# A change to a kernel

A Trainium2 kernel in raw Bass. Each change is traced through the code before it is run; then its result is given, and at the end why.

## The inputs

From the reference program:

~~~python
D_MODEL = 1024
BATCH = 1
SEQ = 512
DEPTH = 1
DEC_BATCH = 1
DEC_SEQ = 1024
PAST_LEN = 128
D_RNN = 1280
N_LRU_BLOCKS = 8
LRU_BLOCK = D_RNN // N_LRU_BLOCKS
LRU_C = 8.0
LRU_CONV_W = 4
LRU_CONV_PAD = (2, 1)
HEAD_DIM = 128
N_HEADS = D_MODEL // HEAD_DIM
N_KV_HEADS = 2
GROUP = N_HEADS // N_KV_HEADS
WINDOW = 128
BLOCK = 128
N_BUCKETS = 32
MAX_DISTANCE = 128
Q_DIM = N_HEADS * HEAD_DIM
KV_DIM = N_KV_HEADS * HEAD_DIM
D_FF = 3 * D_MODEL
FFN_CONV_W = 3
FFN_CONV_PAD = (1, 1)
ALPHA = (2.0 * DEPTH) ** 0.25
BETA = (8.0 * DEPTH) ** -0.25
LN_EPS = 1e-5
NEG_INF = -1e30
SPLIT_SIZES = (D_RNN, D_RNN, Q_DIM, KV_DIM, KV_DIM, D_MODEL, D_MODEL)
SPLIT_IDX = tuple(sum(SPLIT_SIZES[:i + 1]) for i in range(len(SPLIT_SIZES) - 1))
D_IN = sum(SPLIT_SIZES)
V_OFF = 2 * D_RNN + Q_DIM + KV_DIM
kernel_name = "hybrid_rglru_swa_encoder"
~~~

The reference program's inputs, by name, type and shape:

~~~text
x_prompt: float32 [1, 512, 1024]
x_sample: float32 [1, 1024, 1024]
rel_table: float32 [32, 8]
w_in: float32 [1, 1024, 6144]
b_in: float32 [1, 6144]
w_lru_conv: float32 [1, 4, 1280]
b_lru_conv: float32 [1, 1280]
w_rg_a: float32 [1, 2, 8, 160, 160]
b_rg_a: float32 [1, 2, 8, 160]
w_rg_x: float32 [1, 2, 8, 160, 160]
b_rg_x: float32 [1, 2, 8, 160]
lru_lambda: float32 [1, 2, 1280]
w_lru_out: float32 [1, 1280, 1024]
attn_sink: float32 [1, 8]
w_attn_out: float32 [1, 1024, 1024]
w_o: float32 [1, 1024, 1024]
b_o: float32 [1, 1024]
ln1_g: float32 [1, 1024]
ln1_b: float32 [1, 1024]
w_up: float32 [1, 1024, 6144]
b_up: float32 [1, 6144]
w_ffn_conv: float32 [1, 3, 6144]
b_ffn_conv: float32 [1, 6144]
w_down: float32 [1, 3072, 1024]
b_down: float32 [1, 1024]
ln2_g: float32 [1, 1024]
ln2_b: float32 [1, 1024]
~~~

## The kernel

This version passes the check below. Parts that the changes do not touch are left out, as marked.

~~~python
import math
from contextlib import ExitStack, contextmanager
import numpy as np
import concourse.bass as bass
from concourse import mybir
F32 = mybir.dt.float32
F32R = mybir.dt.float32r
ALU = mybir.AluOpType
ACT = mybir.ActivationFunctionType
P = 128
D_MODEL = 1024
KD = D_MODEL // P
# ... lines 13 to 15 left out
REST = BLOCK_CH - P
HALF = P // REST
# ... lines 18 to 20 left out
GROUP = HEADS // KV
D_FF = 3 * D_MODEL
FT = D_FF // P
FG = 4
NG = FT // FG
CH = 512
SLAB = RT * P
GATEW = BLOCK_CH * 4
BAND = 3 * P
# ... lines 30 to 32 left out
EPS = 1e-5
NEG = -1e30
SEQS = (1024, 512)
NAMES = ("x_sample", "x_prompt")
TMAX = max(SEQS)
# ... lines 38 to 46 left out
EARLY = 4
# ... lines 48 to 63 left out
SLOT = UP_SLOT + DOWN_SLOT
# ... lines 65 to 90 left out
def build(nc, A, out):
    ctx = ExitStack()
    with ctx:
# ... lines 94 to 106 left out
        small = place("small", [P, 240])
        raw = [place(f"raw{i}", [P, SLAB]) for i in range(2)]
# ... lines 109 to 112 left out
        gs = place("gs", [96, GATEW], F32R)
# ... lines 114 to 130 left out
        X = [wide, narrow]
# ... lines 132 to 138 left out
        sig = [place(f"sig{i}", [P, TMAX]) for i in range(4)]
# ... lines 140 to 142 left out
        sig_rest = place("sig_rest", [P, TMAX])
# ... lines 144 to 160 left out
        bias = place("bias", [P, GROUP, BAND])
# ... lines 162 to 180 left out
        acc = place("acc", [P, TMAX // P, D_MODEL])
        at_h = spot[0]
        HH = place("HH", [P, FG, TMAX], F32R)
        HL = place("HL", [P, FG, TMAX], F32R)
        at_v = spot[0]
        v_raw = place("v_raw", [P, TMAX + 2])
# ... lines 187 to 192 stand in the diff
        part(at_v)
        g2 = place("g2", [P, D_MODEL])
        part(at_v + 2 * TMAX * 4)
        b2 = place("b2", [P, D_MODEL])
        part(at_h + 3 * TMAX * 4)
        g1_row = place("g1_row", [P, D_MODEL])
# ... lines 199 to 212 left out
        ps = ctx.enter_context(nc.psum_tensor("ps", [P, 8, CH], F32))
# ... lines 214 to 223 left out
        z_dram = [scratch(f"z_dram{q}", (KD, P, T)) for q, T in enumerate(SEQS)]
        def sem(name):
            return ctx.enter_context(nc.semaphore(name))
        class PerSeq:
            every = []
            def __init__(self, name):
                self.sem = sem(name)
# ... lines 231 to 236 stand in the diff
        w_saved = [sem(f"w_saved{i}") for i in range(5)]
        wo_saved = sem("wo_saved")
        gs_saved = sem("gs_saved")
        w_landed = [sem(f"w_landed{i}") for i in range(13)]
        split_done = sem("split_done")
        pool_step = sem("pool_step")
        slab_done = sem("slab_done")
        consts_in = sem("consts_in")
        consts_ready = sem("consts_ready")
        rel_mm = sem("rel_mm")
        rel_evac = sem("rel_evac")
        rel_stored = sem("rel_stored")
        exp_lam = sem("exp_lam")
        dve_step = sem("dve_step")
        act_step = sem("act_step")
        phase_end = sem("phase_end")
        x_landed = [sem(f"x_landed{i}") for i in range(KD // 2)]
# ... lines 254 to 275 stand in the diff
        qkv_split = PerSeq("qkv_split")
        bias_in = PerSeq("bias_in")
        v_turned = PerSeq("v_turned")
# ... lines 279 to 297 left out
        prod_taken = PerSeq("prod_taken")
        mix_split = PerSeq("mix_split")
# ... lines 300 to 311 left out
        up_evac = PerSeq("up_evac")
        conv_done = PerSeq("conv_done")
        gelu_done = PerSeq("gelu_done")
        h_split = PerSeq("h_split")
# ... lines 316 to 322 stand in the diff
        def ln_stat(t):
            return small[:, sm + 8 * t:sm + 8 * t + 8]
# ... lines 325 to 327 left out
        class Order:
            def __init__(self, eng, s):
                self.eng, self.sem, self.count, self.turns = eng, s, 0, 0
            def __call__(self, ins):
                self.count += 1
                ins.then_inc(self.sem, 1)
                self.eng.wait_ge(self.sem, self.turns + self.count)
            @contextmanager
            def loop(self, n, per):
                before = self.count
                with self.eng.Fori(0, n) as i:
# ... lines 339 to 342 left out
                self.count = before + n * per
        def end_phase(eng, number, wait=True):
# ... lines 345 to 357 stand in the diff
            return 2 * T <= TMAX
        def side(buf, jj, T):
            at = (jj % 2) * T if is_short(T) else 0
            return buf[:, at:at + T]
        def side_user(h, jj, T):
            back = 2 if is_short(T) else 1
            k = HALF * h + jj - back
            return None if k < 0 else 5 * (k // HALF) + k % HALF
        REST_TILE = HALF
# ... lines 367 to 378 left out
        def feature_tile(h, jj):
            return BLOCKS + h if jj == REST_TILE else HALF * h + jj
        def behind_gates(h, jj):
            at = slab_at[("gates", h, jj)] + 1
            out = []
            while at < len(order_lru) and order_lru[at][0] != "gates":
                out.append(order_lru[at])
# ... lines 386 to 402 stand in the diff
        def square(d, T):
            if is_short(T):
                return sq[:, d * T:(d + 1) * T]
            return (sq, sig_rest)[d][:, 0:T]
        def store_y(eng, q, T, h, jj):
            tile, number = feature_tile(h, jj), 5 * h + jj
            eng.wait_ge(y_ready[q], number + 2)
            eng.dma_start(yh_dram[q][tile, :, :], tau[number % 2][1][:, 0:T]).then_inc(y_stored[q], 16)
            eng.dma_start(yl_dram[q][tile, :, :], tau[number % 2][0][:, 0:T]).then_inc(y_stored[q], 16)
        with nc.Block() as block:
            @block.sync
            def _(sp):
                def load(s, slot, src, width=D_MODEL):
                    sp.wait_ge(split_done, s + 1)
                    sp.dma_start(raw[slot][:, 0:width], src).then_inc(raw_in[slot], 16)
                def save(s, slot, width=D_MODEL):
                    sp.wait_ge(split_done, s + 3)
                    sp.dma_start(w_split[s, :, :, 0:width], slabs[0][slot][:, :, 0:width].bitcast(F32)).then_inc(
                        w_saved[slot] if slot < 5 else wo_saved, 16)
                def fetch(free, s, slot, width=D_MODEL):
                    sp.wait_ge(slab_done, free)
# ... lines 424 to 432 stand in the diff
                    if jj:
                        store_y(sp, q, T, h, jj - 1)
                T = SEQS[0]
                width_of = [GATEW if e[0] == "gates" else D_MODEL for e in order_lru]
                for n, (kind, h, jj) in enumerate(order_lru):
                    if kind == "gates":
                        load(n, n % 2, A["w_gate"][HALF * h + jj, :, :], GATEW)
                        sp.dma_start(gs_raw[:, :], A["w_gate_rest"][HALF * h + jj, :, :]).then_inc(stack_in, 16)
                    else:
                        load(n, n % 2, A["w_" + kind][feature_tile(h, jj), :, :])
                    if n >= 2:
                        save(n - 2, n % 2, width_of[n - 2])
                        if order_lru[n - 2][0] == "gates":
                            blk = HALF * order_lru[n - 2][1] + order_lru[n - 2][2]
                            sp.dma_start(gs_dram[blk, :, :], gs[:, :].bitcast(F32)).then_inc(gs_saved, 16)
# ... lines 448 to 450 left out
                def two_at_a_time(phase, array, width, width_ahead):
                    s0 = first_slab(0, phase)
                    for k in range(2):
                        load(s0 + k, k, array[k, :, :], width)
                        save(s0 + k - 2, k, width_ahead)
                        if phase == "attn" and order_lru[s0 + k - 2][0] == "gates":
                            sp.dma_start(gs_dram[blk, :, :], gs[:, :].bitcast(F32)).then_inc(gs_saved, 16)
# ... lines 458 to 525 left out
            def _(pool):
# ... lines 527 to 546 left out
                if True:
# ... lines 548 to 567 left out
                    for k in range(KD):
# ... lines 569 to 577 left out
                        pool.tensor_tensor(tail, raw[k % 2][:, 0:D_MODEL], head.bitcast(F32), ALU.subtract).then_inc(split_done, 1)
                        pool.wait_ge(split_done, s0 + k + 3)
                    s0 = first_slab(q, "mlp")
                    def split_mlp(s, n, landed, free, saves):
# ... lines 582 to 586 left out
                        pool.sem_inc(split_begun, 1)
                        order(pool.tensor_scalar(half(0, slot, 0)[:, 0:D_MODEL], raw[n % 2][:, 0:D_MODEL], 1.0, 1.0, ALU.mult, ALU.mult))
                        pool.tensor_tensor(half(0, slot, 1)[:, 0:D_MODEL], raw[n % 2][:, 0:D_MODEL],
                                           half(0, slot, 0)[:, 0:D_MODEL].bitcast(F32), ALU.subtract).then_inc(split_done, 1)
# ... lines 591 to 600 left out
                    with order.loop(NG - 1, 12) as i:
                        for n in range(12):
                            s = s0 + 12 + 12 * i + n
                            split_mlp(s, n, 16 * ((s0 + 12) // 2 + 6 * i + n // 2 + 1), s + 3 - slot_user(n),
                                      use(0, "mlp", n, i + 1) - 1)
                q, T = 1, SEQS[1]
                for k in range(KD):
                    x_q, head, tail = (z[:, k, 0:T] for z in (x_in[q], *X[q]))
# ... lines 609 to 614 stand in the diff
                def bank(group, c):
                    return ps[:, 2 * group + c, :]
                def product(group, T, nk, lhs, rhs, ready=None):
                    last = None
                    for k in range(nk):
                        if ready:
                            ready(k)
                        for n, (wl, xl) in enumerate(((0, 0), (0, 1), (1, 0))):
                            for c in chunks(T):
                                last = nc.tensor.matmul(bank(group, c), lhs(wl, k), rhs(xl, k, c),
# ... lines 625 to 633 left out
                def x_rhs(t, k, c):
                    return X[q][t][:, k, c * CH:(c + 1) * CH]
                def project(group, T, phase, n, nk=KD, rhs=x_rhs, ready=None, g=0):
# ... lines 637 to 644 stand in the diff
                            nc.tensor.matmul(ps[:, hd, :], rel_tab[:, hd * P:(hd + 1) * P], onehot[:, :],
                                             start=True, stop=True).then_inc(rel_mm, 1)
                        pe.wait_ge(rel_evac, HEADS)
                    s0 = first_slab(q, "lru")
                    def proj(e, ready=None):
                        p, n = proj_at[e], slab_at[e]
                        pe.wait_ge(proj_evac[q], p + 1)
                        project(p % 2, T, "lru", n, ready=ready)
                    def gates(h, jj):
                        n = slab_at[("gates", h, jj)]
                        blk = HALF * h + jj
                        slab_in(q, "lru", n)
                        if q:
                            pe.wait_ge(stack_in, 16 * (BLOCKS + blk + 1))
# ... lines 659 to 674 stand in the diff
                        if e[0] == "gates":
                            gates(e[1], e[2])
                        elif e == order_lru[0]:
                            proj(e, lambda k: pe.wait_ge(x_split, KD * q + k + 1))
                        else:
                            proj(e)
                    for m in range(EARLY):
# ... lines 682 to 690 stand in the diff
                    for kv in range(KV):
                        for n in range(EARLY if kv == 0 else 0, 6):
                            g = 6 * kv + n
# ... lines 694 to 707 left out
                        for t in range(nb):
                            last = nc.tensor.transpose(ps[:, 4 + t // 4, (t % 4) * P:(t % 4 + 1) * P],
                                                       qkv[(6 * kv + 5) % 2][:, t * P:(t + 1) * P], ident[:, :])
                        last.then_inc(v_turned[q], 1)
                        pe.wait_ge(qkv_split[q], 5 * (kv + 1))
                        pe.wait_ge(v_split[q], kv + 1)
                        def scores(n, heads):
                            lo, hi = max(0, n - 1), min(nb, n + 2)
                            blk = kv * nb + n
                            for hd in heads:
                                if GROUP * blk + hd >= 2:
                                    pe.wait_ge(scores_out[q], GROUP * blk + hd - 1)
                                for i, (a, b) in enumerate(((QH, KH), (QH, KL), (QL, KH))):
                                    last = nc.tensor.matmul(ps[:, hd % 2, 0:(hi - lo) * P], a[:, hd, n * P:(n + 1) * P],
                                                            b[:, lo * P:hi * P], start=(i == 0), stop=(i == 2))
                                last.then_inc(scores_full[q], 1)
                        def mixture_gates(n, side):
# ... lines 725 to 732 left out
                            for k in range(KD):
                                for i, (wl, xl) in enumerate(((0, 0), (0, 1), (1, 0))):
                                    last = nc.tensor.matmul(ps[:, 2 + side, :],
# ... lines 736 to 740 left out
                        def turn(n):
# ... lines 742 to 745 left out
                            for i in range(hi - lo):
                                if n:
                                    pe.wait_ge(pt_split[q], before)
                                for hd in range(GROUP):
                                    last = nc.tensor.transpose(ps[:, 4 + i, hd * P:(hd + 1) * P],
                                                               probs[blk % 2][:, hd, i * P:(i + 1) * P], ident[:, :])
                                last.then_inc(probs_turned[q], 1)
                        def mix_values(n):
# ... lines 754 to 758 left out
                            for i in range(hi - lo):
                                pe.wait_ge(pt_split[q], before + i + 1)
                                for j, (a, b) in enumerate(((VH, PTH), (VH, PTL), (VL, PTH))):
                                    last = nc.tensor.matmul(ps[:, 7, :], a[:, lo + i, :], b[:, i, :],
# ... lines 763 to 818 left out
                    for tt in range(nt // 2, nt):
# ... lines 820 to 824 left out
                        for k in range(KD):
                            last = mixed_out(tt, k)
# ... lines 827 to 841 left out
                    def up_half(n, side):
# ... lines 843 to 846 left out
                        for k in range(KD):
# ... lines 848 to 852 left out
                            for i, (wl, xl) in enumerate(((0, 0), (0, 1), (1, 0))):
                                last = nc.tensor.matmul(dst, half(q, SLOT[n], wl)[:, k * P:(k + 1) * P],
# ... lines 855 to 857 left out
                    def down_part(g, tt, kk):
# ... lines 859 to 861 left out
                        for n, (wl, xl) in enumerate(((0, 0), (0, 1), (1, 0))):
                            for f in range(2):
                                last = nc.tensor.matmul(ps[:, 2 * pair + f, :], (HH, HL)[xl][:, kk, tt * P:(tt + 1) * P],
# ... lines 865 to 867 left out
                    def down(g, first):
                        for kk in range(FG):
                            for tt in range(first):
# ... lines 871 to 875 left out
                                last = down_part(g, tt, kk)
                                if tt == nt - 1:
                                    last.then_inc(slab_done, 1)
                                elif kk == FG - 1:
                                    last.then_inc(down_full[q], 1)
                        for tt in range(first, nt):
                            if tt >= 4:
                                pe.wait_ge(down_added[q], nt * g + tt - 2)
                            elif tt >= 2:
                                pe.wait_ge(up_evac[q], 8 * g + 7 + tt)
                            for kk in range(FG):
                                last = down_part(g, tt, kk)
                                if tt == nt - 1:
                                    last.then_inc(slab_done, 1)
                                elif kk == FG - 1:
                                    last.then_inc(down_full[q], 1)
# ... lines 892 to 904 left out
                    for n in range(2 * FG):
                        up(NG - 1, n)
                    down(NG - 1, nt // 4 + 1)
                    if q + 1 < len(SEQS):
                        q += 1
                        for n in range(AHEAD):
                            pe.wait_ge(down_added[q - 1], nt * NG + n)
# ... lines 912 to 924 stand in the diff
                                      A[f"xT{q}"][2 * i:2 * i + 2, :, :].rearrange("k p t -> p k t")).then_inc(x_landed[i], 16)
                def head_of_x(q, k):
                    act.wait_ge(x_landed[k // 2], 16 * (q + 1))
                    A1(X[q][0][:, k, 0:SEQS[q]], x_in[q][:, k, 0:SEQS[q]], ACT.Copy).then_inc(x_head_done, 1)
                act.dma_start(cols[:, :], A["cols"]).then_inc(consts_in, 16)
                act.dma_start(ident[:, :], A["ident"]).then_inc(consts_in, 16)
# ... lines 931 to 940 stand in the diff
                        for hd in range(HEADS):
                            act.wait_ge(rel_mm, hd + 1)
                            A1(rel_row[:, hd, :], ps[:, hd, :], ACT.Copy).then_inc(rel_evac, 1)
# ... lines 944 to 946 left out
                        A1(lam_t[1], lam_t[0], ACT.Exp, scale=-1.0).then_inc(exp_lam, 1)
                        for k in range(KD):
# ... lines 949 to 955 stand in the diff
                        A1(dst, psum(n % 2, T), func, bias=b).then_inc(proj_evac[q], 1)
                    def take_channels(h, jj):
                        e, k = ("u", h, jj), HALF * h + jj
                        tile, number = feature_tile(h, jj), channel_at[(h, jj)]
                        if number:
# ... lines 961 to 966 stand in the diff
                        elif k >= 2:
                            act.wait_ge(input_gated[q], 5 * ((k - 2) // HALF) + (k - 2) % HALF + 1)
                        A1((ur if jj == REST_TILE else u[jj % 2])[:, 0:T], u_raw[:, 0:T], ACT.Identity, scale=col("conv_w", tile),
                           bias=col("conv_b", tile)).then_inc(conv_begun[q], 1)
                    def take_gelu(h, jj):
                        last = 5 * (h - 1) + HALF if jj == REST_TILE else side_user(h, jj, T)
                        if last is not None and last >= 0:
                            act.wait_ge(y_ready[q], last + 2)
# ... lines 975 to 978 left out
                    def decays(h, jj, r):
                        n, tile = 5 * h + jj, feature_tile(h, jj)
                        for d in range(2):
                            act.wait_ge(y_stored[q], 32 * n)
                            A1(tau[n % 2][d][:, 0:T], r[d], ACT.Tanh, scale=decay_n[:, bass.ds(d * RT + tile, 1)]).then_inc(decay_done[q], 1)
                        for d in range(2):
                            act.wait_ge(decay_done[q], 6 * n + d + 1)
                            A1(r[d], r[d], ACT.Exp, scale=decay_p[:, bass.ds(d * RT + tile, 1)]).then_inc(decay_done[q], 1)
                        for d in range(2):
                            act.wait_ge(decay_done[q], 6 * n + d + 3)
                            if d and jj < REST_TILE and not is_short(T):
                                act.wait_ge(rest_moved[q], 64 * (HALF * h + jj + 2))
                            A1(square(d, T), r[d], ACT.Square).then_inc(decay_done[q], 1)
                    def roots(h, jj):
                        n = 5 * h + jj
                        for d in range(2):
                            act.wait_ge(q_ready[q], 2 * n + d + 1)
# ... lines 996 to 1003 stand in the diff
                        for jj in range(HALF):
                            blk = HALF * h + jj
                            last = side_user(h, jj, T)
                            for m in range(4):
# ... lines 1008 to 1018 stand in the diff
                            decays(h, jj, [side(r, jj, T) for r in sig[0:2]])
                            if jj == HALF - 1:
                                store_y(act, q, T, h, jj - 1)
                            if h and jj == 0:
                                store_y(act, q, T, 0, REST_TILE)
                            roots(h, jj)
                            if jj < HALF - 1:
                                for e in behind_gates(h, jj):
                                    take(*e)
                        take("g", h, HALF - 1)
                        act.wait_ge(rest_moved[q], 64 * (HALF * h + HALF + 1))
# ... lines 1030 to 1033 left out
                        store_y(act, q, T, h, HALF - 1)
                        if h == 0:
                            take("u", 1, 1)
                            stack_rests(act, q, T, 1, 0)
# ... lines 1038 to 1043 stand in the diff
                    def mix_gate(m, slab, src):
                        act.wait_ge(slab_done, slab + 3)
                        if m >= 2:
                            act.wait_ge(mix_stored[m % 2][q], 16 * (m // 2))
                        A1(mix_out[m % 2][:, 0:T], src, ACT.Identity, bias=col("b_mix", m)).then_inc(mix_taken[q], 1)
# ... lines 1049 to 1051 left out
                    for kv in range(KV):
# ... lines 1053 to 1056 left out
                        for n in range(6):
                            g = 6 * kv + n
                            act.wait_ge(slab_done, s0 + KV_AT[kv] + n + 3)
                            group = n if g < EARLY else g % 2
# ... lines 1061 to 1065 left out
                            if n < GROUP:
                                A1(qkv[g % 2][:, 0:T], psum(group, T), ACT.Identity, scale=SCALE,
                                   bias=q_bias[:, GROUP * kv + n:GROUP * kv + n + 1]).then_inc(qkv_evac[q], 1)
                            else:
                                A1(qkv[g % 2][:, 0:T], psum(group, T), ACT.Identity,
                                   bias=col("b_qkv", 8 + 2 * (n - GROUP) + kv)).then_inc(qkv_evac[q], 1)
# ... lines 1072 to 1076 left out
                        def exps(n):
                            lo, hi = max(0, n - 1), min(nb, n + 2)
                            blk = kv * nb + n
                            stat = small[:, sm + 24 * (blk % 2):sm + 24 * (blk % 2) + 24]
                            act.wait_ge(shift_ready[q], blk + 1)
                            for hd in range(GROUP):
                                A1(probs[blk % 2][:, hd, 0:(hi - lo) * P], probs[blk % 2][:, hd, 0:(hi - lo) * P], ACT.Exp,
                                   bias=stat[:, 4 + hd:5 + hd], accum_out=stat[:, 8 + hd:9 + hd]).then_inc(act_step, 1)
# ... lines 1085 to 1172 left out
                    def normalise_token_tile(tt):
                        stat = ln_stat(tt % 4)
                        act.wait_ge(norm_ready[q], tt + 1)
                        A1(acc[:, tt, :], acc[:, tt, :], ACT.Identity, scale=stat[:, 3:4],
                           bias=stat[:, 4:5]).then_inc(normed[q], 1)
                    def take_back(half):
                        for k in range(KD):
# ... lines 1180 to 1183 left out
                            A1(x1[g % 2][:, 0:TH], ps[:, 4 + 2 * half + k % 2, 0:TH], ACT.Identity, scale=col("ln1_g", k),
                               bias=col("ln1_b", k)).then_inc(x1_made[q], 1)
                    for tt in range(nt):
# ... lines 1187 to 1191 left out
                        A1(ln_stat(tt % 4)[:, 2:3], ln_stat(tt % 4)[:, 1:2], ACT.Sqrt).then_inc(std_ready[q], 1)
# ... lines 1193 to 1199 left out
                    act.wait_ge(pads_clear[q], 6)
                    with act.Fori(0, NG) as g:
                        for n in range(FG):
                            for k, dst in enumerate((v_raw, g_raw)):
                                act.wait_ge(slab_done, s0 + 12 * g + 2 * n + k + 3)
                                act.wait_ge(conv_done[q], 2 * FG * g + 2 * n + k + 1)
                                A1(dst[:, 1:T + 1], psum(k, T), ACT.Identity,
                                   bias=col("b_up", FT * k + FG * g + n)).then_inc(up_evac[q], 1)
                            act.wait_ge(conv_done[q], 2 * FG * g + 2 * n + 4)
                            A1(g_conv[:, 0:T], g_conv[:, 0:T], ACT.Gelu_apprx_tanh).then_inc(gelu_done[q], 1)
                    act.dma_start(g2[:, :], A["ln2_g"].partition_broadcast(P)).then_inc(affine_in[q], 16)
                    if q + 1 < len(SEQS):
                        load_x(q + 1)
                    act.wait_ge(h_split[q], FG * NG)
                    act.dma_start(b2[:, :], A["ln2_b"].partition_broadcast(P)).then_inc(affine_in[q], 16)
                    if q + 1 < len(SEQS):
                        for k in range(KD):
# ... lines 1217 to 1237 stand in the diff
                V = nc.vector
                def psum(group, T):
                    return ps[:, 2 * group:2 * group + T // CH, :].rearrange("p a b -> p (a b)")
                def tell(ins, s, value):
                    ins.then_inc(s, 1)
                    dve.wait_ge(s, value)
                def log_sigmoid_of_lambda():
# ... lines 1245 to 1257 left out
                    order(V.scalar_tensor_tensor(out=t0, in0=t0, scalar=1.0, in1=s, op0=ALU.add, op1=ALU.mult))
                    order(V.tensor_scalar(t0, t0, -2.0, None, ALU.mult))
                    order(V.scalar_tensor_tensor(out=t0, in0=lam, scalar=0.0, in1=t0, op0=ALU.min, op1=ALU.add))
                    order(V.tensor_scalar(decay_p, t0, 8.0, None, ALU.mult))
                    order(V.tensor_scalar(decay_n, t0, -8.0, None, ALU.mult))
                def tail_of_x(q, k):
                    dve.wait_ge(x_head_done, KD * q + k + 1)
# ... lines 1265 to 1277 stand in the diff
                            tail_of_x(0, k)
                    s0 = first_slab(q, "lru")
                    tell(V.memset(u_raw[:, 0:2], 0.0), pads_clear[q], 1)
                    tell(V.memset(u_raw[:, T + 2:T + 4], 0.0), pads_clear[q], 2)
                    def convolve(h, jj):
                        number, tile = channel_at[(h, jj)], feature_tile(h, jj)
                        dst = ur if jj == REST_TILE else u[jj % 2]
                        dve.wait_ge(conv_begun[q], number + 1)
                        for k in range(1, 4):
                            ins = V.scalar_tensor_tensor(out=dst[:, 0:T], in0=u_raw[:, k:k + T], scalar=col("conv_w", RT * k + tile),
# ... lines 1288 to 1297 left out
                    def decay_steps(h, jj, r, i, chan):
# ... lines 1299 to 1301 left out
                        for d in range(2):
                            dve.wait_ge(decay_done[q], 6 * n + 5 + d)
# ... lines 1304 to 1306 left out
                    def recur(h, jj, r, i, gate):
                        n = 5 * h + jj
                        tau_j = [t[:, 0:T] for t in tau[n % 2]]
                        for d in range(2):
                            dve.wait_ge(root_done[q], 2 * n + d + 1)
# ... lines 1312 to 1315 left out
                        dve.wait_ge(proj_evac[q], proj_at[("g", h, jj)] + 3)
                        order(V.tensor_tensor(tau_j[0], tau_j[0], gate, ALU.mult))
                        dve.wait_ge(y_stored[q], 32 * (n + 1))
# ... lines 1319 to 1326 left out
                    for h in range(2):
                        for jj in range(HALF):
                            blk = HALF * h + jj
# ... lines 1330 to 1336 stand in the diff
                            if jj < HALF - 1 and blk + 2 < BLOCKS:
                                convolve((blk + 2) // HALF, (blk + 2) % HALF)
                        dve.wait_ge(rest_moved[q], 64 * (HALF * h + HALF + 1))
# ... lines 1340 to 1343 left out
                            split_channels(1, REST_TILE)
                        recur(h, REST_TILE, r_i[0:2], r_i[2:4], gelu_gr[:, 0:T])
# ... lines 1346 to 1351 stand in the diff
                            g = 6 * kv + n
                            hd, tl = (QH[:, n, 0:T], QL[:, n, 0:T]) if n < GROUP else (KH[:, 0:T], KL[:, 0:T])
# ... lines 1354 to 1357 left out
                            tell(V.tensor_tensor(tl, qkv[g % 2][:, 0:T], hd.bitcast(F32), ALU.subtract),
# ... lines 1359 to 1365 left out
                        def shift(n):
# ... lines 1367 to 1370 left out
                            stat = small[:, sm + 24 * (blk % 2):sm + 24 * (blk % 2) + 24]
# ... lines 1372 to 1383 left out
                        def normalise(n):
# ... lines 1385 to 1387 left out
                            stat = small[:, sm + 24 * (blk % 2):sm + 24 * (blk % 2) + 24]
# ... lines 1389 to 1437 left out
                    def statistics(src, stat, stats6, announce, value):
                        for half in range(2):
                            order(V.bn_stats(stats6[:, 6 * half:6 * half + 6], src[:, CH * half:CH * (half + 1)]))
                        order(V.bn_aggr(stat[:, 0:2], stats6))
                        tell(V.tensor_scalar(stat[:, 1:2], stat[:, 1:2], EPS, None, ALU.add), announce, value)
# ... lines 1443 to 1446 left out
                    stats6 = small[:, sm + 48:sm + 60]
# ... lines 1448 to 1495 left out
                    def pair(g, n):
                        for k, (src, dst) in enumerate(((v_raw, v_conv), (g_raw, g_conv))):
                            tile = FT * k + FG * g + n
                            dve.wait_ge(up_evac[q], 2 * FG * g + 2 * n + k + 3)
# ... lines 1500 to 1503 left out
                            tell(V.scalar_tensor_tensor(out=dst[:, 0:T], in0=src[:, 2:T + 2], scalar=col("fconv_w", 4 * FT + tile),
                                                        in1=dst[:, 0:T], op0=ALU.mult, op1=ALU.add),
                                 conv_done[q], 2 * FG * g + 2 * n + k + 3)
                        dve.wait_ge(gelu_done[q], FG * g + n + 1)
                        order(V.tensor_tensor(v_conv[:, 0:T], v_conv[:, 0:T], g_conv[:, 0:T], ALU.mult))
                        if n == 0:
                            dve.wait_ge(slab_done, s0 + 12 * g + 2)
# ... lines 1511 to 1522 stand in the diff
                        order(V.scalar_tensor_tensor(out=acc[:, tt, :], in0=acc[:, tt, :], scalar=ALPHA, in1=g1_row[:, :],
                                                     op0=ALU.mult, op1=ALU.mult))
                        order(V.tensor_tensor(acc[:, tt, :], acc[:, tt, :], down_row[:, :], ALU.add))
# ... lines 1526 to 1538 left out
                    with order.loop(NG - 2, FG * 6) as i:
                        for n in range(FG):
                            pair(i + 1, n)
                        for tt in range(nt):
                            add_down(i + 1, tt)
                    for n in range(FG):
                        pair(NG - 1, n)
# ... lines 1546 to 1560 stand in the diff
    return blocks // nb * pt_before(nb, nb) + pt_before(blocks % nb, nb)
def bucket_onehot():
    rel = np.arange(RELW) - 255
# ... lines 1564 to 1636 left out
~~~

## The check

Each version is built for the chip and then run in the instruction-level simulator with its race detector on. The run must end, and the outputs must be finite and agree with the reference within bounds. A version can fail by a data race, a semaphore race, a deadlock, NaN or inf, wrong values, a read of memory that it has not written, or a refusal by the build. The simulator fills memory that was never written with NaN and refuses most reads of bytes that still belong to an earlier tile.

## Change 1, to the kernel above

~~~diff
--- before.py
+++ after.py
@@ -187,6 +187,8 @@
         g_raw = place("g_raw", [P, TMAX + 2])
         v_conv = place("v_conv", [P, TMAX])
         g_conv = place("g_conv", [P, TMAX])
+        squares = g_conv
+        eps = small[:, 112:113]
         for i in range(2, 5):
             W.append(place(f"W{i}", [P, 2, D_MODEL], F32R))
         W += lanes
@@ -231,6 +233,8 @@
                 PerSeq.every.append(self.sem)
             def __getitem__(self, q):
                 return self.sem
+        def of_each(name):
+            return [sem(f"{name}_{q}") for q in range(len(SEQS))]
         raw_in = [sem(f"raw_in{i}") for i in range(2)]
         stack_in = sem("stack_in")
         split_begun = sem("split_begun")
@@ -254,22 +258,22 @@
         x_head_done = sem("x_head_done")
         x_split = sem("x_split")
         cleared = sem("cleared")
-        pads_clear = PerSeq("pads_clear")
-        proj_evac = PerSeq("proj_evac")
-        gate_full = PerSeq("gate_full")
-        gate_evac = PerSeq("gate_evac")
-        raw_read = PerSeq("raw_read")
-        u_split = PerSeq("u_split")
-        stack_moved = PerSeq("stack_moved")
-        rest_moved = PerSeq("rest_moved")
-        conv_begun = PerSeq("conv_begun")
-        input_gated = PerSeq("input_gated")
-        decay_done = PerSeq("decay_done")
-        q_ready = PerSeq("q_ready")
-        root_done = PerSeq("root_done")
-        scan_done = PerSeq("scan_done")
-        y_ready = PerSeq("y_ready")
-        y_stored = PerSeq("y_stored")
+        pads_clear = of_each("pads_clear")
+        proj_evac = of_each("proj_evac")
+        gate_full = of_each("gate_full")
+        gate_evac = of_each("gate_evac")
+        raw_read = of_each("raw_read")
+        u_split = of_each("u_split")
+        stack_moved = of_each("stack_moved")
+        rest_moved = of_each("rest_moved")
+        conv_begun = of_each("conv_begun")
+        input_gated = of_each("input_gated")
+        decay_done = of_each("decay_done")
+        q_ready = of_each("q_ready")
+        root_done = of_each("root_done")
+        scan_done = of_each("scan_done")
+        y_ready = of_each("y_ready")
+        y_stored = of_each("y_stored")
         mix_taken = PerSeq("mix_taken")
         mix_stored = [PerSeq(f"mix_stored{i}") for i in range(2)]
         qkv_evac = PerSeq("qkv_evac")
@@ -316,7 +320,7 @@
         down_full = PerSeq("down_full")
         down_added = PerSeq("down_added")
         affine_in = PerSeq("affine_in")
-        var2 = PerSeq("var2")
+        mean2 = PerSeq("mean2")
         std2 = PerSeq("std2")
         out_ready = PerSeq("out_ready")
         out_stored = [sem(f"out_stored{i}") for i in range(2)]
@@ -345,13 +349,6 @@
             eng.drain().then_inc(phase_end, 1)
             if wait:
                 eng.wait_ge(phase_end, 3 * number)
-        def between(eng, q, clears):
-            if clears:
-                for s in PerSeq.every:
-                    eng.sem_clear(s)
-                eng.sem_inc(cleared, 1)
-            eng.wait_ge(cleared, q)
-            eng.drain()
         def chunks(T):
             return range(T // CH)
         def is_short(T):
@@ -386,17 +383,21 @@
                 at += 1
             return out
         phases = ["lru", "attn", "mlp"]
-        def stored_early(q):
-            return sum(T // P - 2 for T in SEQS[:q + 1])
+        def out_before(q):
+            return sum(T // P // 2 for T in SEQS[:q])
         def end_of(q, phase):
             return q * len(phases) + phases.index(phase) + 1
+        def gate_banks(T):
+            return 4 if is_short(T) else 2
+        def gate_bank(i, T):
+            return 4 + i % 4 if is_short(T) else 4 + 2 * (i % 2)
         def stack_rests(eng, q, T, h, jj):
             eng.wait_ge(u_split[q], channel_at[(h, REST_TILE)] + 1)
             rows = slice(REST * jj, REST * (jj + 1))
             for n, src in enumerate((ur_head, ur_tail, ur_head)):
                 eng.dma_start(u_stack[REST * n:REST * (n + 1), 0:T].bitcast(F32), src[rows, 0:T].bitcast(F32)).then_inc(stack_moved[q], 16)
         def move_rest_gates(eng, q, T, h, jj):
-            eng.wait_ge(gate_evac[q], 5 * (HALF * h + jj + 1) + 2)
+            eng.wait_ge(gate_evac[q], 5 * (HALF * h + jj + 1) + gate_banks(T))
             for m in range(4):
                 eng.dma_start(sigr[m][REST * jj:REST * (jj + 1), 0:T],
                               sig_rest[REST * m:REST * (m + 1), 0:T]).then_inc(rest_moved[q], 16)
@@ -424,9 +425,6 @@
                     sp.dma_start(slabs[1][slot][:, :, 0:width].bitcast(F32), w_split[s, :, :, 0:width]).then_inc(w_landed[slot], 16)
                 def moves_of_block(q, T, h, jj):
                     if jj == 0:
-                        if q and h == 0:
-                            sp.wait_ge(cleared, q)
-                            sp.drain()
                         sp.wait_ge(y_ready[q], 5 * h + 1)
                     move_rest_gates(sp, q, T, h, jj)
                     stack_rests(sp, q, T, h, jj + 1)
@@ -609,6 +607,10 @@
                     pool.wait_ge(x_head_done, KD * q + k + 1)
                     pool.tensor_tensor(tail, x_q, head.bitcast(F32), ALU.subtract).then_inc(x_split, 1)
                     pool.wait_ge(x_split, KD * q + k + 1)
+                pool.wait_ge(phase_end, 3 * end_of(0, "mlp"))
+                for s in PerSeq.every:
+                    pool.sem_clear(s)
+                pool.sem_inc(cleared, 1)
             @block.tensor
             def _(pe):
                 pe.sem_inc(slab_done, 2)
@@ -637,8 +639,6 @@
                     slab_in(q, phase, n, g)
                     product(group, T, nk, slab_lhs(slot_of(q, phase, n)), rhs, ready).then_inc(slab_done, 1)
                 for q, T in enumerate(SEQS):
-                    if q:
-                        between(pe, q, False)
                     if q == 0:
                         pe.wait_ge(consts_in, 64)
                         for hd in range(HEADS):
@@ -659,16 +659,16 @@
                         pe.wait_ge(u_split[q], channel_at[(h, jj)] + 1)
                         pe.wait_ge(stack_moved[q], 48 * (blk + 1))
                         for m in range(5):
-                            group = 2 + (5 * blk + m) % 2
+                            first = gate_bank(5 * blk + m, T)
                             pe.wait_ge(gate_evac[q], 5 * blk + m + 1)
                             w = [half(q, slot_of(q, "lru", n), t) for t in range(2)]
                             ut = (u_head, u_tail)
                             for i, (wl, xl) in enumerate(((0, 0), (0, 1), (1, 0))):
                                 for c in chunks(T):
-                                    nc.tensor.matmul(bank(group, c), w[wl][:, m * P:(m + 1) * P],
+                                    nc.tensor.matmul(ps[:, first + c, :], w[wl][:, m * P:(m + 1) * P],
                                                      ut[xl][:, c * CH:(c + 1) * CH], start=(i == 0), stop=False)
                             for c in chunks(T):
-                                last = nc.tensor.matmul(bank(group, c), gs[:, m * P:(m + 1) * P],
+                                last = nc.tensor.matmul(ps[:, first + c, :], gs[:, m * P:(m + 1) * P],
                                                         u_stack[:, c * CH:(c + 1) * CH], start=False, stop=True)
                             last.then_inc(gate_full[q] if m < 4 else slab_done, 1)
                     for e in order_lru[AHEAD if q else 0:]:
@@ -682,9 +682,11 @@
                         if m < 2:
                             pe.wait_ge(proj_evac[q], 20 + m + 1)
                         else:
-                            pe.wait_ge(gate_evac[q], 40 + m - 2 + 1)
+                            pe.wait_ge(gate_evac[q], 41 if m == 2 else 40 + gate_banks(T) - 1 if is_short(T) else 42)
                         project(m, T, "attn", m)
                     end_phase(pe, end_of(q, "lru"))
+                    if q:
+                        pe.wait_ge(cleared, 1)
                     s0 = first_slab(q, "attn")
                     nb = T // P
                     per_block = 2 // len(chunks(T))
@@ -912,13 +914,16 @@
                             project(n, SEQS[q], "lru", n,
                                     ready=lambda k: pe.wait_ge(x_split, KD * q + k + 1))
                         q -= 1
-                    end_phase(pe, end_of(q, "mlp"))
+                    end_phase(pe, end_of(q, "mlp"), wait=False)
             @block.scalar
             def _(act):
                 order = Order(act, act_step)
                 A1 = nc.scalar.activation
                 def psum(group, T):
                     return ps[:, 2 * group:2 * group + T // CH, :].rearrange("p a b -> p (a b)")
+                def gate_psum(i, T):
+                    first = gate_bank(i, T)
+                    return ps[:, first:first + T // CH, :].rearrange("p a b -> p (a b)")
                 def load_x(q):
                     for i in range(KD // 2):
                         act.dma_start(x_in[q][:, 2 * i:2 * i + 2, 0:SEQS[q]],
@@ -931,10 +936,7 @@
                 act.dma_start(onehot[:, :], A["onehot"]).then_inc(consts_in, 16)
                 act.dma_start(rel_tab[:, :], A["rel_tab"]).then_inc(consts_in, 16)
                 for q, T in enumerate(SEQS):
-                    if q:
-                        between(act, q, True)
-                    for s, n in ((proj_evac, 2), (gate_evac, 2), (rest_moved, 64), (y_stored, 32),
-                                 (up_evac, 2)):
+                    for s, n in ((proj_evac, 2), (gate_evac, gate_banks(T)), (rest_moved, 64), (y_stored, 32)):
                         act.sem_inc(s[q], n)
                     if q == 0:
                         load_x(0)
@@ -949,7 +951,6 @@
                             head_of_x(0, k)
                         act.wait_ge(rel_stored, 16)
                     s0 = first_slab(q, "lru")
-                    act.wait_ge(pads_clear[q], 2)
                     def take_projection(e, dst, func, b):
                         n = proj_at[e]
                         act.wait_ge(slab_done, s0 + slab_at[e] + 3)
@@ -961,6 +962,8 @@
                             act.wait_ge(raw_read[q], number)
                         take_projection(e, u_raw[:, 2:T + 2], ACT.Identity, col("b_u", tile))
                         act.wait_ge(proj_evac[q], proj_at[e] + 3)
+                        if number == 0:
+                            act.wait_ge(pads_clear[q], 2)
                         if jj == REST_TILE:
                             if h:
                                 act.wait_ge(input_gated[q], 5)
@@ -996,8 +999,6 @@
                             A1(tau[n % 2][d][:, 0:T], tau[n % 2][d][:, 0:T], ACT.Sqrt).then_inc(root_done[q], 1)
                     take("u", 0, REST_TILE)
                     take("u", 0, 0)
-                    if q:
-                        act.wait_ge(out_stored[1], 16 * 2 * q)
                     stack_rests(act, q, T, 0, 0)
                     take("u", 0, 1)
                     for h in range(2):
@@ -1008,11 +1009,11 @@
                                 act.wait_ge(gate_full[q], 4 * blk + m + 1)
                                 if last is not None:
                                     act.wait_ge(scan_done[q], 2 * last + 4)
-                                A1(side(sig[m], jj, T), psum(2 + (5 * blk + m) % 2, T), ACT.Sigmoid,
+                                A1(side(sig[m], jj, T), gate_psum(5 * blk + m, T), ACT.Sigmoid,
                                    bias=col("b_gate", 8 * m + blk)).then_inc(gate_evac[q], 1)
                             act.wait_ge(slab_done, s0 + slab_at[("gates", h, jj)] + 3)
                             act.wait_ge(rest_moved[q], 64 * (blk + 1))
-                            A1(sig_rest[:, 0:T], psum(2 + (5 * blk + 4) % 2, T), ACT.Sigmoid,
+                            A1(sig_rest[:, 0:T], gate_psum(5 * blk + 4, T), ACT.Sigmoid,
                                bias=col("b_gate_rest", blk)).then_inc(gate_evac[q], 1)
                             if jj == HALF - 1:
                                 move_rest_gates(act, q, T, h, jj)
@@ -1038,6 +1039,9 @@
                     store_y(act, q, T, 1, REST_TILE)
                     act.wait_ge(y_stored[q], 32 * (RT + 1))
                     end_phase(act, end_of(q, "lru"))
+                    if q:
+                        act.wait_ge(cleared, 1)
+                    act.sem_inc(up_evac[q], 2)
                     s0 = first_slab(q, "attn")
                     nb = T // P
                     per_block = 2 // len(chunks(T))
@@ -1217,21 +1221,22 @@
                             head_of_x(q + 1, k)
                     def store_out(tt):
                         act.wait_ge(out_ready[q], tt + 1)
-                        act.dma_start(out[q][tt * P:(tt + 1) * P, :], acc[:, tt, :]).then_inc(out_stored[tt >= nt - 2], 16)
+                        act.dma_start(out[q][tt * P:(tt + 1) * P, :], raw[tt % 2][:, 0:D_MODEL]).then_inc(out_stored[tt % 2], 16)
                     for tt in range(nt):
                         stat = small[:, sm + 8 * (tt % 2):sm + 8 * (tt % 2) + 8]
-                        act.wait_ge(var2[q], tt + 1)
-                        A1(stat[:, 2:3], stat[:, 1:2], ACT.Sqrt).then_inc(std2[q], 1)
+                        act.wait_ge(mean2[q], tt + 1)
+                        order(A1(squares[:, :], acc[:, tt, :], ACT.Square, bias=stat[:, 1:2], accum_out=stat[:, 4:5]))
+                        A1(stat[:, 2:3], stat[:, 4:5], ACT.Sqrt, scale=1.0 / D_MODEL, bias=eps).then_inc(std2[q], 1)
                         if tt:
                             store_out(tt - 1)
                     store_out(nt - 1)
-                    act.wait_ge(out_stored[0], 16 * (stored_early(q)))
+                    if q + 1 == len(SEQS):
+                        for k in range(2):
+                            act.wait_ge(out_stored[k], 16 * (out_before(q) + nt // 2))
                     if q == 0:
                         for slot in range(2, 5):
                             act.wait_ge(w_saved[slot], 16 * TOTAL[0][slot])
-                    if q + 1 == len(SEQS):
-                        act.wait_ge(out_stored[1], 16 * 2 * (q + 1))
-                    end_phase(act, end_of(q, "mlp"))
+                    end_phase(act, end_of(q, "mlp"), wait=False)
             @block.vector
             def _(dve):
                 order = Order(dve, dve_step)
@@ -1265,13 +1270,11 @@
                     tell(V.tensor_tensor(X[q][1][:, k, 0:SEQS[q]], x_in[q][:, k, 0:SEQS[q]], X[q][0][:, k, 0:SEQS[q]].bitcast(F32),
                                          ALU.subtract), x_split, KD * q + k + 1)
                 for q, T in enumerate(SEQS):
-                    if q:
-                        between(dve, q, False)
-                    for s, n in ((scan_done, 2), (y_ready, 1), (prod_taken, 2), (mix_split, 2),
-                                 (conv_done, 2), (down_added, 1)):
+                    for s, n in ((scan_done, 2), (y_ready, 1)):
                         dve.sem_inc(s[q], n)
                     if q == 0:
                         dve.wait_ge(consts_in, 64)
+                        order(V.memset(eps, EPS))
                         log_sigmoid_of_lambda()
                         order(V.tensor_scalar(q_bias, cols[:, COLS["b_qkv"]:COLS["b_qkv"] + HEADS], SCALE, None, ALU.mult))
                         for k in range(KD):
@@ -1330,7 +1333,7 @@
                             if blk < BLOCKS - 1:
                                 dve.wait_ge(slab_done, s0 + slab_at[("gates", h, jj)] + 3)
                                 split_channels((blk + 1) // HALF, (blk + 1) % HALF)
-                            dve.wait_ge(gate_evac[q], 5 * blk + 4 + 2)
+                            dve.wait_ge(gate_evac[q], 5 * blk + 5 + gate_banks(T) - 1)
                             r_i = [side(z, jj, T) for z in sig]
                             decay_steps(h, jj, r_i[0:2], r_i[2:4], u[jj % 2])
                             recur(h, jj, r_i[0:2], r_i[2:4], side(gelu_g, jj, T))
@@ -1346,6 +1349,10 @@
                         if h == 0:
                             convolve(1, 1)
                     end_phase(dve, end_of(q, "lru"))
+                    if q:
+                        dve.wait_ge(cleared, 1)
+                    for s, n in ((prod_taken, 2), (mix_split, 2), (conv_done, 2), (down_added, 1)):
+                        dve.sem_inc(s[q], n)
                     nb = T // P
                     for kv in range(KV):
                         for n in range(5):
@@ -1511,12 +1518,14 @@
                         order(V.tensor_copy(HH[:, n, 0:T], v_conv[:, 0:T]))
                         tell(V.tensor_tensor(HL[:, n, 0:T], v_conv[:, 0:T], HH[:, n, 0:T].bitcast(F32), ALU.subtract),
                              h_split[q], FG * g + n + 1)
-                    def add_down(g, tt):
-                        bank = 2 * ((tt + 2) % 4)
+                    def wait_down(g, tt):
                         if tt < nt - 1:
                             dve.wait_ge(down_full[q], (nt - 1) * g + tt + 1)
                         else:
                             dve.wait_ge(slab_done, s0 + 12 * g + 14)
+                    def add_down(g, tt):
+                        bank = 2 * ((tt + 2) % 4)
+                        wait_down(g, tt)
                         tell(V.tensor_tensor(acc[:, tt, :], ps[:, bank:bank + 2, :].rearrange("p a b -> p (a b)"), acc[:, tt, :], ALU.add),
                              down_added[q], nt * g + tt + 2)
                     def start_sum(tt):
@@ -1546,15 +1555,20 @@
                     dve.wait_ge(affine_in[q], 32)
                     for tt in range(nt):
                         stat = small[:, sm + 8 * (tt % 2):sm + 8 * (tt % 2) + 8]
-                        row = acc[:, tt, :]
-                        add_down(NG - 1, tt)
-                        statistics(row, stat, stats6, var2[q], tt + 1)
-                        order(V.scalar_tensor_tensor(out=row, in0=row, scalar=stat[:, 0:1], in1=g2[:, :], op0=ALU.subtract, op1=ALU.mult))
+                        row = raw[tt % 2][:, 0:D_MODEL]
+                        bank = 2 * ((tt + 2) % 4)
+                        wait_down(NG - 1, tt)
+                        tell(V.tensor_tensor_reduce(out=acc[:, tt, :], in0=ps[:, bank:bank + 2, :].rearrange("p a b -> p (a b)"),
+                                                    in1=acc[:, tt, :], scale=1.0, scalar=0.0, op0=ALU.add, op1=ALU.add,
+                                                    accum_out=stat[:, 0:1]), down_added[q], nt * (NG - 1) + tt + 2)
+                        tell(V.tensor_scalar(stat[:, 1:2], stat[:, 0:1], -1.0 / D_MODEL, None, ALU.mult), mean2[q], tt + 1)
+                        dve.wait_ge(out_stored[tt % 2], 16 * (out_before(q) + tt // 2))
+                        order(V.scalar_tensor_tensor(out=row, in0=acc[:, tt, :], scalar=stat[:, 1:2], in1=g2[:, :], op0=ALU.add, op1=ALU.mult))
                         dve.wait_ge(std2[q], tt + 1)
                         order(V.reciprocal(stat[:, 3:4], stat[:, 2:3]))
                         tell(V.scalar_tensor_tensor(out=row, in0=row, scalar=stat[:, 3:4], in1=b2[:, :], op0=ALU.mult, op1=ALU.add),
                              out_ready[q], tt + 1)
-                    end_phase(dve, end_of(q, "mlp"))
+                    end_phase(dve, end_of(q, "mlp"), wait=False)
 def pt_before(n, nb):
     return sum(min(nb, i + 2) - max(0, i - 1) for i in range(n))
 def pt_count(blocks, nb):
~~~

### Trace

1. Hunks in order.
- New names `squares = g_conv` and `eps = small[:, 112:113]`.
- `of_each` gives one semaphore per sequence; sixteen LRU semaphores move from `PerSeq` to it.
- `var2` becomes `mean2`.
- `between`, which cleared and synchronised the engines, goes.
- `stored_early` becomes `out_before`; `gate_banks` and `gate_bank` appear, and `move_rest_gates` waits on the former.
- SP loses its `cleared` wait and drain.
- Pool, after its last work, waits `phase_end` at 9, clears every `PerSeq` semaphore and increments `cleared`.
- PE, ACT and DVE lose `between` at the start of q=1, gain `wait_ge(cleared, 1)` after the LRU phase, and stop waiting at the end of "mlp".
- The starting increments of `up_evac`, `prod_taken`, `mix_split`, `conv_done` and `down_added` move behind that wait.
- Gate PSUM banks become four single banks for T=512.
- The `pads_clear` wait on ACT moves past the first `take_projection`; the `out_stored[1]` wait before `stack_rests` goes.
- The last layer norm uses `tensor_tensor_reduce`, an ACT `Square` with an accumulator, and `raw` as output staging.

2. Gate banks, T=512. Gate i = 5·blk+m uses bank 4+i%4. ACT first adds 4 to `gate_evac[1]`; PE waits i+1. Gate 0 needs 1, gate 3 needs 4, and both pass at once. Gate 4 (bank 4) needs 5, so gate 0 is evacuated. Gate 20 needs 21, hence 17 evacuations, gate 16 included, which is the last in its bank. Gate 39 needs 40, or gate 35 gone. For T=1024 the start is 2 and banks are 4,5 or 6,7, as `bank(group, c)` gave with group 2 or 3. Both sides use `gate_bank`, ACT through `gate_psum`.

3. Consumers of the count. DVE waits 5·blk+5+`gate_banks`−1; with the start removed that is 5·blk+4 evacuations, the four main gates of the block. `move_rest_gates` waits for 5·(blk+1) evacuations, which includes the rest gate. EARLY projections: m=2 uses bank 4 (and 5 when long). Short: the last use of bank 4 is gate 36, and 41−4=37 evacuations cover it. m=3 uses bank 6, whose last gate is 38; the wait is 40+4−1=43, so 39 evacuations cover it. Long: gate 38 needs 41 and gate 39 needs 42. The conditional parses that way.

4. Can PE's q=1 gates overwrite banks DVE still reads for q=0? The last adds read `2*((tt+2)%4)`: tt=4 bank 4, tt=5 bank 6, tt=6 bank 0, tt=7 bank 2. Before the early projections PE waits `down_added` at 8·NG+n, and tt=6 tells 8·(NG−1)+8 = 8·NG. The add of tt=6 follows 4 and 5 in DVE order, each told and waited for, so banks 4 to 7 are free. n=1 waits for tt=7, bank 2. The increment now sits on `tensor_tensor_reduce`, the reader itself, so completion carries it.

5. New semaphores. The AHEAD projections skip `proj_evac`; later ones wait p+1 on `proj_evac[1]`, which starts at 2. `y_ready[1]` starts at 1 only when DVE enters q=1, behind its drain, so SP's `wait_ge(y_ready[q], 5 * h + 1)` cannot pass early. All sixteen are distinct per sequence, so no stale q=0 value can meet a q=1 wait.

6. Pool's clear. `phase_end` reaches 9 after three phases by three engines. Could a tenth increment stand in for a missing ninth? An engine's q=1 LRU end needs the other two to have worked in q=1: PE needs `gate_evac[1]` and `u_split[1]`, ACT needs `gate_full[1]` and `q_ready[1]`, DVE needs `gate_evac[1]`. So nine means each engine has drained its q=0 work. Uses of remaining `PerSeq` names on PE, ACT and DVE in q=1 printed here follow `wait_ge(cleared, 1)`. The moved starting increments also follow it.

7. SP lost its `cleared` wait. Its printed q=1 LRU lines touch only per-sequence names, `slab_done` and `w_landed`. Its attention and mlp lines (458 to 525) are left out, so whether an SP use of, say, `mix_taken` is ordered behind the clear is not visible. Slab fetches in that part wait on `slab_done`, which PE raises beyond the early attention slabs only after `cleared`.

8. Statistics. `tensor_tensor_reduce` has one PSUM tensor input and one SBUF input; the Trainium skill's PSUM page allows VectorE at most one PSUM tensor input. `stat[:, 0:1]` holds the sum; the told `tensor_scalar` makes −mean. ACT computes Square(x−mean), summed into column 4, then Sqrt(sum/1024 + eps); `order` sits between them. Lines where `act_step` is counted after `exps` are left out, so that the count agrees there is not shown. DVE waits `std2`, takes the reciprocal, and applies scale and shift. The formula is right: (x−mean)·g2/std + b2. Stat slots alternate by tt%2; tt+2 writes column 0 only after DVE passed `std2` at tt+1.

9. `eps` at column 112: the value of `sm` is left out. The stats use sm to sm+60 and the memset comes before `log_sigmoid_of_lambda`, so an overlap would spoil it; no printed line shows one. DVE writes it before any reader, and ACT reads it only after `mean2`.

10. `squares`: g_conv is TMAX=1024 fp32, as wide as D_MODEL. Taking the four buffers as consecutive, g_conv starts at about at_v+12304. g2 fills at_v to +4096 and b2 +8192 to +12288, so neither touches it. The last DVE read of g_conv, the product, precedes `mean2`.

11. `raw` as staging. Pool read `raw` to split the last slabs; PE used those slabs before raising `down_full`, and DVE waits for that through `wait_down`. Reuse: tt=0,1 wait for 0, tt=2 for 16, tt=7 for 48; in q=1, tt=0 waits 64, which is all four q=0 stores of that slot, and tt=3 waits 80. The end waits 96 on each, 4+2 stores. Counts agree.

12. Overlap of the q=0 tail with q=1. ACT's `store_out(nt - 1)` waits `out_ready` at 8, DVE's last q=0 write, so ACT's q=1 writes follow DVE. Output DMAs now read `raw`, not `acc`, which covers the dropped `out_stored[1]` wait.

13. DVE no longer waits for ACT's `w_saved` waits before its `u_raw` pad memsets. W2 to W4 follow g_conv in the mlp region; an overlap of `u_raw` with them would race with the save DMAs. The line placing `u_raw` is left out. Every other DVE write in the q=1 LRU follows an ACT evacuation, hence those waits.

14. The moved `pads_clear` wait: the projection writes columns 2 to T+1, the memsets the columns outside, so the bytes are disjoint. In q=0 the first projection needs all of `x_split`, which DVE raises there, so the earlier DVE work is done. The scaling into `ur` follows the wait, and DVE reads `u_raw` only after `conv_begun`.

15. Weighing. Every count and printed order closes. The riskiest new access is DVE's write of `raw` under a store in flight, closed by `dve.wait_ge(out_stored[tt % 2], 16 * (out_before(q) + tt // 2))`. What remains lies in unseen lines: a data race on the pads, or SP against the clear. A pass is the forecast, with a data race the likeliest alternative.

Verdict before the run: it passes the check (chance of passing: 66 in 100).

### Result

The version failed with a data race.

~~~text
RaceCondition: Single-core race (core 0)
READ(sig1_75) without proper synchronization with prior op WRITE(sig1_75) which is Activation instruction #659, but this READ is only synchronized with Activation instructions through #658.
Prior Instruction I-14251 : ACT Activation wait:S[gate_full_1]>=2 out=[dt.float32@sig1_75_set:[[1024, 128], [1, 512]]] in=[dt.float32@ps_set+2560:[[4096, 128], [1, 512]], dt.float32@cols_49_set+98:[[422, 128], [1, 1]], 1, 0] func=ActivationFunctionType.Sigmoid  update:S[gate_evac_1]++1
Current Instruction I-14262 : ACT Activation wait:S[y_stored_1]>=0 out=[dt.float32@tau01_79_set:[[1024, 128], [1, 512]]] in=[dt.float32@sig1_75_set:[[1024, 128], [1, 512]], 0, dt.float32@small_51_set+30:[[240, 128], [1, 1]], 0] func=ActivationFunctionType.Tanh  update:S[decay_done_1]++1
~~~

## Trying a fix

The Tanh in `decays` reads `sig[1]` in q=1, block 0, while ACT is synchronized with its own work only through #658; the Sigmoid #659, gate m=1, wrote it. No wait on `gate_evac` stands before `decays`. The cover came through PE: gate m=4 waits for 5·blk+5, and ACT waits for that gate's `slab_done`. With a start of 2 this meant three evacuations of the block, m=0 to 2. The changed start, `(gate_evac, gate_banks(T))`, is 4 when short, so it means only m=0. The repair tried here gives ACT its own completion wait and keeps the four banks. Counting all five evacuations, 5·(blk+1)+`gate_banks(T)`, is the wait `move_rest_gates` already makes on ACT when jj is HALF-1. The other printed readers of the gates wait on `gate_evac` or `rest_moved`.

~~~diff
--- before.py
+++ after.py
@@ -1018,4 +1018,5 @@
                             if jj == HALF - 1:
                                 move_rest_gates(act, q, T, h, jj)
+                            act.wait_ge(gate_evac[q], 5 * (blk + 1) + gate_banks(T))
                             decays(h, jj, [side(r, jj, T) for r in sig[0:2]])
                             if jj == HALF - 1:
~~~

The wait counts the start and every evacuation through the current block's rest gate, so both Sigmoid outputs are complete before Tanh reads them. All five instructions are already issued by ACT and need nothing behind this wait, so it adds no deadlock, and it leaves no increment uncounted. The banks stay four. The remaining risk is a second fault later in q=1, above all the left-out SP lines against Pool's clear of the shared semaphores. Chance of passing: 66 in 100.

The patched version passed the check.

The run confirms that ACT's own wait closes the pair with the four banks kept; the patched version was not run on a chip. The patch cures the fault but orders more than needed: this call of `decays` reads only `sig[0:2]`, so by the printed lines `5 * blk + 2 + gate_banks(T)` would cover both reads. "No wait on `gate_evac` stands before `decays`" holds only for jj below HALF-1.

## Why change 1 failed

The rule, that on ACT a read must be synchronized with an earlier write even on the same engine, comes from the message. Before the change the write was covered indirectly: PE's back-pressure wait on `gate_evac` before the rest gate counted it, and ACT's `slab_done` wait handed that order back.

On a chip the harm is unclear: the Trainium skill's VectorE page measures stale same-engine reads, and one intervening op removed those on DVE. Four ACT instructions stand between here; that case is not run.

The trace in hindsight. Step 3 went wrong. It listed the "Consumers of the count" as DVE, `move_rest_gates` and the EARLY projections, all of which wait on `gate_evac` by name, and left out ACT itself, whose `decays` read `sig[0:2]` after ACT wrote them. Step 2 had the deciding number, "Gate 4 (bank 4) needs 5, so gate 0 is evacuated", but used it only for bank reuse.

The printed loop shows the gap: `move_rest_gates` is called on ACT only for `jj == HALF - 1`, and `rest_moved` starts at 64, so block 0's wait on it is met at once.

Step 15's "Every count and printed order closes" is therefore false. Its two alternatives, the pads of step 13 and SP against the clear of step 7, were not reported; the patched version changes neither the pad memsets nor SP and passes the check.

To carry over. When more buffers let a producer run further ahead, recount every ordering that its back-pressure wait gave indirectly, including an engine's reads of its own earlier writes, not only reuse of the buffers.
